# A change to a kernel

A Trainium2 kernel in raw Bass. Each change is traced through the code before it is run; then its result is given, and at the end why.

## The inputs

From the reference program:

~~~python
D_MODEL = 1024
BATCH = 1
SEQ = 256
DEPTH = 1
D_MIX = D_MODEL
ATTN_WIDTH = D_MIX // 2
HGRN_WIDTH = D_MIX - ATTN_WIDTH
ATTN_HEAD_DIM = 64
N_Q_HEADS = ATTN_WIDTH // ATTN_HEAD_DIM
N_KV_HEADS = 2
KV_WIDTH = N_KV_HEADS * ATTN_HEAD_DIM
WINDOW = 128
ATTN_BLOCK = 128
HGRN_HEAD_DIM = 128
N_HGRN_HEADS = HGRN_WIDTH // HGRN_HEAD_DIM
HGRN_CHUNK = 64
N_EXPERTS = 32
TOP_K = 4
D_EXPERT = D_MODEL
SWIGLU_LIMIT = 7.0
SWIGLU_ALPHA = 1.702
LN_EPS = 1e-5
RMS_EPS = 1e-6
DEEPNORM_ALPHA = (2.0 * DEPTH) ** 0.25
DEEPNORM_BETA = (8.0 * DEPTH) ** -0.25
IN_WIDTHS = (ATTN_WIDTH, KV_WIDTH, KV_WIDTH, HGRN_WIDTH, HGRN_WIDTH, HGRN_WIDTH, HGRN_WIDTH, HGRN_WIDTH)
IN_COLS = sum(IN_WIDTHS)
IN_SPLITS = tuple(int(c) for c in np.cumsum(IN_WIDTHS)[:-1])
kernel_name = 'hymba_swa_hgrn2_moe_encoder'
_drawn_inputs = setup_inputs
def setup_inputs(seed: int = 0) -> dict:
    key = jax.random.key(seed)
    ks = jax.random.split(key, 20)
    f32 = jnp.float32
    nrm = lambda k, shape, sc: jax.random.normal(k, shape, f32) * sc
    col_scale = jnp.concatenate([
        jnp.full((w,), sc, f32) for w, sc in zip(
            IN_WIDTHS, (1.0, 1.0, DEEPNORM_BETA, 1.0, DEEPNORM_BETA, 1.0, 1.0, 1.0))])
    return {
        'x': nrm(ks[0], (BATCH, SEQ, D_MODEL), 1.0),
        'emb_ln_g': 1.0 + nrm(ks[1], (D_MODEL,), 0.02),
        'emb_ln_b': nrm(ks[2], (D_MODEL,), 0.02),
        'w_in': nrm(ks[3], (DEPTH, D_MODEL, IN_COLS), D_MODEL ** -0.5) * col_scale,
        'attn_sink': nrm(ks[4], (DEPTH, N_Q_HEADS), 0.5),
        'hgrn_lb_logits': nrm(ks[5], (2, DEPTH + 1, HGRN_WIDTH), 0.1),
        'hgrn_norm_g': 1.0 + nrm(ks[6], (DEPTH, HGRN_WIDTH), 0.02),
        'w_out': nrm(ks[7], (DEPTH, D_MIX, D_MODEL), D_MIX ** -0.5 * DEEPNORM_BETA),
        'ln1_g': 1.0 + nrm(ks[8], (DEPTH, D_MODEL), 0.02),
        'ln1_b': nrm(ks[9], (DEPTH, D_MODEL), 0.02),
        'w_router': nrm(ks[10], (DEPTH, D_MODEL, N_EXPERTS), D_MODEL ** -0.5),
        'b_router': nrm(ks[11], (DEPTH, N_EXPERTS), 0.01),
        'w_up': nrm(ks[12], (DEPTH, N_EXPERTS, D_MODEL, 2 * D_EXPERT), D_MODEL ** -0.5),
        'b_up': nrm(ks[13], (DEPTH, N_EXPERTS, 2 * D_EXPERT), 0.01),
        'w_down': nrm(ks[14], (DEPTH, N_EXPERTS, D_EXPERT, D_MODEL), D_EXPERT ** -0.5 * DEEPNORM_BETA),
        'b_down': nrm(ks[15], (DEPTH, N_EXPERTS, D_MODEL), 0.01),
        'ln2_g': 1.0 + nrm(ks[16], (DEPTH, D_MODEL), 0.02),
        'ln2_b': nrm(ks[17], (DEPTH, D_MODEL), 0.02),
    }
def setup_inputs(seed=0):
    import zlib
    import numpy as np
    out = dict(_drawn_inputs(seed))
    spreads = {}
    factors = {'attn_sink': 4.59,
     'hgrn_norm_g': 4.64,
     'b_router': 2.935,
     'b_up': 8.0,
     'b_down': 8.0,
     'ln2_g': 2.864,
     'ln2_b': 2.874}
    for name, (base, spread) in spreads.items():
        noise = np.random.default_rng([zlib.crc32(name.encode()), seed]).standard_normal(out[name].shape)
        drawn = base * np.exp(spread * noise) if base else spread * noise
        out[name] = __import__('jax').numpy.asarray(drawn.astype(out[name].dtype))
    for name, factor in factors.items():
        out[name] = (out[name] * factor).astype(out[name].dtype)
    return out
~~~

## The kernel

This version passes the check below. Parts that the changes do not touch are left out, as marked.

~~~python
from contextlib import ExitStack
import concourse.bass as bass
from concourse import mybir
F32 = mybir.dt.float32
BF16 = mybir.dt.bfloat16
I32 = mybir.dt.int32
U32 = mybir.dt.uint32
ALU = mybir.AluOpType
ACT = mybir.ActivationFunctionType
AX_X = mybir.AxisListType.X
P = 128
TOPK = 4
WINDOW = 128
HG_CHUNK = 64
LIMIT, SIG_ALPHA = 7.0, 1.702
# ... lines 16 to 20 left out
def counted(eng, sem):
    state = {"n": 0}
    def tick(ins):
        state["n"] += 1
        ins.then_inc(sem, 1)
    def settle():
        eng.wait_ge(sem, state["n"])
# ... lines 28 to 31 left out
def encoder_layer(nc, x, emb_ln_g, emb_ln_b, w_in, attn_sink, hgrn_lb_logits, hgrn_norm_g, w_out,
                  ln1_g, ln1_b, w_router, b_router, w_up, b_up, w_down, b_down, ln2_g, ln2_b, out):
    D = x.shape[2]
    KT = D // P
    TT = x.shape[1] // P
    TOK = TT * P
    NE = w_router.shape[2]
    FF = w_down.shape[2]
# ... lines 40 to 42 left out
    HW = hgrn_norm_g.shape[1]
    NH = HW // P
    NC = TOK // HG_CHUNK
    NPASS = NE + TOK * TOPK // (SLOTS + 1) + 1
    NPASS += NPASS % 2
    UPC, DNC = KT // 2, KT // 4
    CHUNKS = UPC + DNC
    CW = 4 * FF
# ... lines 51 to 53 left out
    GI = {g[0]: n for n, g in enumerate(GROUPS)}
    UNITS = [(n, h) for n, _, w in GROUPS for h in range(w // 256)]
    UI = {u: i for i, u in enumerate(UNITS)}
    WBUF = 6
    with ExitStack() as ctx:
        def sb(name, shape, dt=F32):
            return ctx.enter_context(nc.sbuf_tensor(name, shape, dt))
        def sem(name):
            return ctx.enter_context(nc.semaphore(name))
        bank = [ctx.enter_context(nc.psum_tensor(f"bank{i}", [P, 512], F32)) for i in range(8)]
        ring = sb("ring", [P, CHUNKS, CW])
        halves = ring[:, :, :].rearrange("p c (a n) -> p (c a) n", a=2)
        wbuf = sb("wbuf", [P, WBUF // 2, 4096])
        hT = sb("hT", [P, KT, TOK])
        half = ring[:, :, :].rearrange("p c (a n) -> p (c a) n", a=4)
        def wide(i):
            return half[:, i, :]
# ... lines 71 to 80 left out
        ysb = wbuf[:, 0, 0:512]
        xT = wbuf[:, 0, 512:1024].rearrange("p (k s) -> p k s", k=KT)
        actT = wbuf[:, 0, 1024:1536]
        bup = wbuf[:, 0, 2048:3072]
        bup16 = bup.bitcast(BF16)
        braw = halves[0:3 * NE, 2, :]
        bsplit = halves[:, 3, 0:1024]
        bsplit16 = bsplit.bitcast(BF16)
        glu, lin, sig = (wbuf[:, 0, o:o + 512] for o in (1536, 3072, 3584))
        act_ = sig
        X = sb("X", [P, TT, D])
        route = hT[:, :, :].rearrange("p k n -> p (k n)")
        hot = route[:, 0:2 * TT * TOPK * NE].rearrange("p (m t j e) -> p m t j e", m=2, t=TT, j=TOPK)
        pick = route[:, 512:512 + TT * SLOTS].rearrange("p (t n) -> p t n", t=TT)
        gpick = route[:, 640:640 + TT * 2 * SLOTS].rearrange("p (t n) -> p t n", t=TT)
        keyp, gatep = (route[:, o:o + TT * NPASS].rearrange("p (t n) -> p t n", t=TT) for o in (1024, 1152))
        keyT = route[0:NE, 1280:1280 + TOK]
# ... lines 98 to 116 stand in the diff
        ones = sb("ones", [P, P])
        below = sb("below", [P, P])
        maskF = sb("maskF", [P, P])
        maskB = sb("maskB", [P, P])
        dist = sb("dist", [P, TT, TOK])
        iota_s = sb("iota_s", [P, 2, SLOTS])
        part = sb("part", [P, 1])
        epsc = sb("epsc", [P, 2])
        warm = sb("warm", [P, 1])
        normg = sb("normg", [P, HW])
        wr = sb("wr", [P, KT, NE])
        br = sb("br", [P, NE])
        sink = sb("sink", [P, HQ])
        rows = sb("rows", [32, P])
        embT = sb("embT", [P, 2, KT])
        lbt = sb("lbt", [P, 2, 2, NH])
        lb = sb("lb", [P, 2, NH])
        oml = sb("oml", [P, 2, NH])
        lbs = sb("lbs", [P, 2, NH])
        lbe = sb("lbe", [P, 2, 2, NH])
# ... lines 137 to 141 left out
        decay = sb("decay", [P, 2, NH * NC])
        ssq = sb("ssq", [P, TT, NH])
        rr = sb("rr", [P, TT, NH])
# ... lines 145 to 149 left out
        g4 = sb("g4", [P, TT, TOPK])
        gs = sb("gs", [P, TT])
        mask = sb("mask", [P, TT, NE])
        gate = sb("gate", [P, TT, NE])
        key = sb("key", [P, TT, NE])
        cnt = sb("cnt", [NE, 8])
        esel = sb("esel", [P, NPASS])
        base = sb("base", [NE, NPASS])
        plan = sb("plan", [1, NPASS + 2], I32)
        xg = dist[:, :, :].rearrange("p t n -> p (t n)")
        bsel = sb("bsel", [P, SLOTS], BF16)
        trio = sb("trio", [P, NE])
        putT = sb("putT", [P, TOK])
        names = ("x_in0 x_in1 emb_in rows_in ln1_in ln2_in par_in "
                 "wout_in bias_in braw_in bup_split bup_in zeroed consts h_ready lb_ps proj_done job_done logf_ready logf_in exps_in "
                 "k_ready var_ready std_ready zg_sig mx_ready prob_ready prob_shared rec_cat rms_std mix_half "
# ... lines 166 to 178 stand in the diff
        def two_of(name):
            return [("proj", name, 0), ("proj", name, 1)]
        STEPS = [("hT", t, i) for t in range(TT) for i in range(2)]
        STEPS += two_of("qa") + [("proj", "kv", 0)] + two_of("zf0") + two("score", 0) + two("score", 1)
        STEPS += two_of("zf1") + two("pT", 0) + two("score", 2)
        STEPS += two_of("qh") + two("pT", 1) + two("score", 3)
        STEPS += [("proj", "ih", 0), ("pv", 0, 0), ("proj", "ih", 1)] + two("pT", 2) + two("kpT", 0)
        STEPS += [("proj", "zg", 0)] + two("kpT", 1) + two("aT", 0) + two("aT", 1) + two("pT", 3)
        STEPS += [("proj", "zg", 1), ("pv", 1, 0), ("kv", 0, 0), ("kv", 1, 0)]
        STEPS += [("kv", 0, 1), ("kv", 1, 1), ("mix", 1, (0, 0)), ("kv", 0, 2), ("kv", 1, 2), ("mix", 1, (0, 1))]
        STEPS += [("o", 0, 0), ("mix", 0, (0, 0)), ("mix", 0, (0, 1)), ("catT", 2, 0), ("o", 1, 0)]
        STEPS += [("mix", 0, (1, 0)), ("catT", 3, 0), ("mix", 0, (1, 1)), ("mix", 1, (1, 0)), ("mix", 1, (1, 1))]
        STEPS += two("x1T", 0) + [("logit", 0, 0)] + two("x1T", 1) + [("logit", 1, 0)]
        jobs = [x for x in STEPS if x[0] not in ("proj", "mix", "logit")]
        J = {j: n for n, j in enumerate(jobs)}
        def job_is_done(eng, j):
# ... lines 195 to 198 left out
            return bank[J[j] % 4]
        def read(ins, j):
            ins.then_inc(job_read[J[j] % 4], 1)
        def proj_bank(name, i):
            return bank[4 + 2 * (GI[name] % 2) + i]
        def kpt(d):
            return hg[d]["Dl"].rearrange("p (t n) -> p t n", t=TT)
        def a_of(d):
            return hg[d]["A"][:, 0:TT * NH * HG_CHUNK].rearrange("p (t h n) -> p t h n", t=TT, h=NH)
        def unit_is_done(eng, name, half=1):
            eng.wait_ge(s["proj_done"], UI[name, half if (name, 1) in UI else 0] + 1)
        def tiles_of(ap, c):
            return ap.rearrange("p (h c n) -> p c h n", h=2, c=2)[:, c]
        def pair(name, c):
            return proj_bank(name, c)[:, :].rearrange("p (h n) -> p h n", h=2)
        def chunk_of(d, i):
# ... lines 215 to 237 stand in the diff
                sp.dma_start(X[:, t, :], x_v[:, t, :]).then_inc(s[f"x_in{t}"], 16)
            for u, (name, h) in enumerate(UNITS):
                if u == WBUF:
                    for i in range(3):
                        sp.dma_start(braw[i * NE:(i + 1) * NE, :], b_up[0]).then_inc(s["braw_in"], 16)
                if u >= WBUF:
                    sp.wait_ge(s["proj_done"], u - WBUF + 1)
                if u == 2:
                    for i, v in enumerate((emb_ln_g, emb_ln_b)):
                        sp.dma_start(lnp[:, i, :], v.partition_broadcast(P)).then_inc(s["emb_in"], 16)
                c0 = GROUPS[GI[name]][1] + 256 * h
                sp.dma_start(w_raw(u).rearrange("p (k n) -> p k n", k=KT),
                             w_in_v[:, :, c0:c0 + 256]).then_inc(win_in[u % WBUF], 16)
            sp.wait_ge(s["proj_done"], 8)
            sp.wait_ge(s["bup_split"], 7)
            sp.dma_start(bup, bsplit).then_inc(s["bup_in"], 16)
            sp.wait_ge(s["proj_done"], len(UNITS) - 3)
            for g in range(NG):
                sp.dma_start(wbuf[g * DH:(g + 1) * DH, 1, :].rearrange("p (k n) -> p k n", k=QPG),
                             w_out[0][g * QPG * DH:(g + 1) * QPG * DH, :].rearrange("(k p) n -> p k n", p=DH)).then_inc(s["wout_in"], 16)
            sp.wait_ge(s["proj_done"], len(UNITS) - 1)
            sp.dma_start(wbuf[:, 2, :].rearrange("p (k n) -> p k n", k=4), w_out_v[:, 4:8, :]).then_inc(s["wout_in"], 16)
            for t in range(TT):
                job_is_read(sp, ("pv", t, 0))
            sp.dma_start(lnp[:, 0, :], ln1_g[0].partition_broadcast(P)).then_inc(s["ln1_in"], 16)
            sp.dma_start(lnp[:, 1, :], ln1_b[0].partition_broadcast(P)).then_inc(s["ln1_in"], 16)
            for n in (0, 2, 3):
                load_chunk(sp, n)
            sp.wait_ge(s["mix_half"], TT)
            load_chunk(sp, 6)
            sp.wait_ge(s["job_done"], J["o", 1, 0] + 1)
# ... lines 269 to 287 stand in the diff
                e = sp.value_load(plan[0:1, bass.ds(p, 1)], min_val=0, max_val=NE - 1)
                for c in range(CHUNKS):
                    sp.wait_ge(s["chunk_used"], p * CHUNKS + c + 1 - CHUNKS)
                    load_chunk(sp, FIXED * CHUNKS + c, e)
            for i, v in enumerate((ln2_g, ln2_b)):
                sp.dma_start(lnp[:, i, :], v[0].partition_broadcast(P)).then_inc(s["ln2_in"], 16)
            for t in range(TT):
                for n in range(2):
                    w = slice(n * D // 2, (n + 1) * D // 2)
                    sp.wait_ge(s["y_normed"], 2 * t + n + 1)
                    sp.dma_start(out_v[:, t, w], X[:, t, w]).then_inc(s["stored"], 16)
            sp.wait_ge(s["stored"], 16 * 2 * TT)
        @block.gpsimd
        def _(pool):
            link, _, _, _ = counted(pool, s["pool_step"])
# ... lines 303 to 306 left out
            link(g.memset(ident[:, :], 0.0))
            const(g.affine_select(out=ident[:, :], in_=ident[:, :], compare_op=ALU.not_equal, fill=1.0, base=0,
# ... lines 309 to 320 left out
            link(g.iota(dist[:, :, :], pattern=[[-P, TT], [1, TOK]], base=0, channel_multiplier=-1,
                        allow_small_or_imprecise_dtypes=True))
            link(g.affine_select(out=dist[:, :, :], in_=dist[:, :, :], compare_op=ALU.is_ge, fill=FAR,
                                 base=WINDOW, pattern=[[P, TT], [-1, TOK]], channel_multiplier=1))
            const(g.affine_select(out=dist[:, :, :], in_=dist[:, :, :], compare_op=ALU.is_ge, fill=-FAR,
                            base=WINDOW, pattern=[[-P, TT], [1, TOK]],
# ... lines 327 to 334 left out
            second, third = slice(NE, 2 * NE), slice(2 * NE, 3 * NE)
# ... lines 336 to 348 left out
        def _(act):
# ... lines 350 to 385 left out
            def sig_gate(d):
                name = f"zf{d}"
                unit_is_done(act, name)
                tick(a.activation(tiles_of(hg[d]["k"], 0), pair(name, 0), ACT.Sigmoid))
                a.activation(tiles_of(hg[d]["k"], 1), pair(name, 1), ACT.Sigmoid).then_inc(proj_read[GI[name]], 1)
# ... lines 391 to 400 left out
            def probs(b):
                act.wait_ge(s["mx_ready"], b + 1)
                for j in range(QPG):
                    sc = score[b % 2][:, j * TOK:(j + 1) * TOK]
# ... lines 405 to 427 left out
            tick(a.copy(tiles_of(q4, 0), pair("qa", 0)))
            a.copy(tiles_of(q4, 1), pair("qa", 1)).then_inc(proj_read[GI["qa"]], 1)
# ... lines 430 to 450 left out
            for t in range(TT):
                job_is_done(act, ("o", t, 0))
                for h in range(NH):
                    w = slice(h * P, (h + 1) * P)
                    ins = a.activation(scanm[:, t * HW + h * P:t * HW + (h + 1) * P], job_bank(("o", t, 0))[:, w], ACT.Square,
                                       accum_out=ssq[:, t, h:h + 1])
                    tick(ins)
                settle()
                a.activation(rr[:, t, :], ssq[:, t, :], ACT.Sqrt, bias=epsc[:, 1:2], scale=1.0 / P).then_inc(s["rms_std"], 1)
                if t == 0:
                    job_is_done(act, ("catT", 2, 0))
                    read(a.copy(hT[:, 4:8, 0:P], job_bank(("catT", 2, 0))[:, :].rearrange("p (k n) -> p k n", k=4)),
                         ("catT", 2, 0))
            ln_std(1, 0)
            turned("x1T", 0, 0)
            turned("x1T", 0, 1)
            ln_std(1, 1)
            turned("x1T", 1, 0)
            preload(ACT.Exp)
            act.wait_ge(s["top_ready"], 1)
# ... lines 471 to 479 stand in the diff
            def expert_pass(p, last=False):
                for n in range(2):
                    act.wait_ge(s["glu_ready"], 2 * p + n + 1)
                    w = slice(n * 256, n * 256 + 256)
                    a.activation(sig[:, w], glu[:, w], ACT.Sigmoid, scale=SIG_ALPHA).then_inc(s["sig_ready"], 1)
                if last:
# ... lines 486 to 497 stand in the diff
            act.wait_ge(s["bias_in"], 32)
            act.sem_inc(s["put_ready"], 1)
            act.sem_inc(s["y_ready"], 1)
            last_pass = act.value_load(plan[0:1, NPASS + 1:NPASS + 2], min_val=NE - 1, max_val=NPASS - 2)
            expert_pass(0)
            with act.Fori(1, last_pass) as p:
                expert_pass(p)
            expert_pass(last_pass, last=True)
            for t in range(TT):
                ln_std(2, t)
        @block.vector
        def _(dve):
            v = nc.vector
            link, tick, settle, vstate = counted(dve, s["dve_step"])
            def norm_stats(src, t):
                for h in range(2):
                    tick(v.bn_stats(st[:, t, h, :], src[:, t, h * 512:(h + 1) * 512]))
# ... lines 515 to 542 left out
            v.tensor_tensor(lbe[:, :, :, :], lbt[:, :, :, :],
                            lbs[:, :, :].unsqueeze(2).broadcast_to([P, 2, 2, NH]), ALU.subtract).then_inc(s["lbm_ready"], 1)
            dve.wait_ge(s["consts"], CONSTS)
            link(v.tensor_tensor(trio[:, :], ident[:, 0:NE], ident[:, NE:2 * NE], ALU.add))
            link(v.tensor_tensor(trio[:, :], trio[:, :], ident[:, 2 * NE:3 * NE], ALU.add))
# ... lines 548 to 560 left out
            for g in range(NG):
                for o in range(2):
                    tick(v.tensor_copy(kpad[o * DH:(o + 1) * DH, g, o, :], proj_bank("kv", 0)[g * DH:(g + 1) * DH, 0:TOK]))
            tick(v.tensor_copy(va[:, :, :], proj_bank("kv", 1)[:, 0:TOK].rearrange("p (t n) -> p t n", t=TT)))
            settle()
            dve.sem_inc(proj_read[GI["kv"]], 1)
            def cseq(ap):
                return ap.rearrange("p (c n) -> p c n", n=HG_CHUNK)
            def gates(d):
                dve.wait_ge(proj_read[GI[f"zf{d}"]], 1)
                B = hg[d]
                for h in range(NH):
                    w = slice(h * TOK, (h + 1) * TOK)
# ... lines 574 to 576 left out
            def rescaled(d):
                B = hg[d]
                dve.wait_ge(s["logf_in"], d + 1)
                way = slice(None, None, -1) if d else slice(None)
                link(v.tensor_tensor_scan(B["C"][:, way], scanm, B["C"][:, way], 0.0, ALU.mult, ALU.add))
                last, ref = (HG_CHUNK - 1, HG_CHUNK // 2) if d == 0 else (0, HG_CHUNK - 1 - HG_CHUNK // 2)
                C3 = cseq(B["C"])
                shape = [P, NH * NC, HG_CHUNK]
                v.tensor_tensor(cseq(B["A"]), C3, C3[:, :, ref:ref + 1].broadcast_to(shape),
                                ALU.subtract).then_inc(s["exps_in"], 1)
                v.tensor_tensor(cseq(B["Dl"]), C3[:, :, last:last + 1].broadcast_to(shape), C3,
                                ALU.subtract).then_inc(s["exps_in"], 1)
            def q_in():
                unit_is_done(dve, "qh")
                tick(v.tensor_copy(tiles_of(qhT, 0), pair("qh", 0)))
                tick(v.tensor_copy(tiles_of(qhT, 1), pair("qh", 1)))
                settle()
                dve.sem_inc(proj_read[GI["qh"]], 1)
            def scaled(d):
                B = hg[d]
                dve.wait_ge(s["k_ready"], 4 * d + 4)
                last = HG_CHUNK - 1 if d == 0 else 0
                tick(v.tensor_copy(decay[:, d, :], cseq(B["qe"])[:, :, last]))
# ... lines 600 to 605 left out
            def scores(b):
# ... lines 607 to 609 left out
                for h in range(2):
                    job_is_done(dve, ("score", b, h))
                    for q in range(2):
                        head = g * QPG + 2 * q + h
                        slope = 2.0 ** (-8.0 * (head + 1) / HQ)
                        ins = v.scalar_tensor_tensor(
                            out=score[b % 2][:, (2 * q + h) * TOK:(2 * q + h + 1) * TOK], in0=dist[:, t, :],
                            scalar=slope * DH ** 0.5, in1=job_bank(("score", b, h))[:, q * TOK:(q + 1) * TOK],
# ... lines 618 to 629 left out
            def shared(b):
# ... lines 631 to 634 left out
                v.tensor_tensor(sc, sc, rden[:, b % 2, :].unsqueeze(2).broadcast_to([P, QPG, TOK]),
                                ALU.mult).then_inc(s["prob_shared"], 1)
            def masked(d):
                for t in range(TT):
                    job_is_done(dve, ("aT", d, t))
                    read(v.copy_predicated(a_of(d)[:, t, :, :],
                                           (maskF, maskB)[d][:, 0:HG_CHUNK].bitcast(I32).unsqueeze(1).broadcast_to([P, NH, HG_CHUNK]),
                                           job_bank(("aT", d, t))[:, 0:NH * HG_CHUNK].rearrange("p (h n) -> p h n", h=NH)),
                         ("aT", d, t))
            def states(d, i):
# ... lines 645 to 648 left out
                else:
                    job_is_read(dve, ("kv", d, i - 1))
                    for h in range(NH):
                        w = slice(h * P, (h + 1) * P)
# ... lines 653 to 655 left out
                        if h < NH - 1:
# ... lines 657 to 686 left out
            dve.sem_inc(proj_read[GI["zg"]], 1)
# ... lines 688 to 690 left out
            for t in range(TT):
                dve.wait_ge(s["rms_std"], t + 1)
                link(v.reciprocal(rr[:, t, :], rr[:, t, :]))
                for h in range(NH):
# ... lines 695 to 699 left out
                dve.sem_inc(s["rec_cat"], 1)
                dve.sem_inc(job_read[J["o", t, 0] % 4], 1)
# ... lines 702 to 711 left out
            for t in range(TT):
                for n in range(2):
                    dve.wait_ge(s["mix_done"], 2 * t + n + 1)
                    w = slice(n * 512, n * 512 + 512)
# ... lines 716 to 721 left out
                for n in range(2):
                    w = slice(n * 512, n * 512 + 512)
# ... lines 724 to 734 left out
            dve.sem_inc(s["top_ready"], 1)
# ... lines 736 to 748 left out
            for t in range(TT):
                v.tensor_scalar(pick[:, t, :], iota_s[:, 0, :], key[:, t, 0:1], None, ALU.is_equal).then_inc(s["picked"], 1)
            v.tensor_copy(bsel[:, :], trio[:, 0:1].broadcast_to([P, SLOTS])).then_inc(s["picked"], 1)
# ... lines 752 to 761 left out
            for i in range(1, TOK // SLOTS):
# ... lines 763 to 766 left out
            tick(v.tensor_copy(keyT, bank[5][0:NE, 0:TOK]))
            for c in range(2):
                tick(v.tensor_copy(putT[c * SLOTS:c * SLOTS + NE, :], bank[5][0:NE, TOK:2 * TOK]))
# ... lines 770 to 780 left out
            dve.sem_inc(s["sel_ready"], 1)
            tick(v.tensor_scalar(ident_a[:, :], ident[:, :], DEEP_ALPHA, None, ALU.mult))
# ... lines 783 to 791 left out
            dve.sem_inc(s["plan_read"], 1)
            done = vstate["n"]
            def expert_pass(p, here, following, last=False):
                dve.wait_ge(s["put_ps"], p + 1)
                for t in range(TT):
                    v.tensor_scalar(gpick[:, t, :], iota_s[:, :, :].rearrange("p a n -> p (a n)"),
                                    keyp[:, t, here], gatep[:, t, here],
                                    ALU.is_equal, ALU.mult).then_inc(s["picked"], 1)
                dve.wait_ge(s["gath_done"], p + 1)
                dve.wait_ge(s["chunk_used"], p * CHUNKS + 1)
                for t in range(0 if last else TT):
                    v.tensor_scalar(pick[:, t, :], iota_s[:, 0, :], keyp[:, t, following], None,
                                    ALU.is_equal).then_inc(s["picked"], 1)
                if not last:
                    v.tensor_copy(bsel[:, :], esel[:, following].broadcast_to([P, SLOTS])).then_inc(s["picked"], 1)
                for n in range(2):
                    dve.wait_ge(s["chunk_used"], p * CHUNKS + UPC)
# ... lines 809 to 822 stand in the diff
            expert_pass(0, slice(0, 1), slice(1, 2))
            last_pass = dve.value_load(plan[0:1, NPASS + 1:NPASS + 2], min_val=NE - 1, max_val=NPASS - 2)
            with dve.Fori(1, last_pass) as p:
                expert_pass(p, bass.ds(p, 1), bass.ds(p + 1, 1))
            expert_pass(last_pass, bass.ds(last_pass, 1), None, last=True)
            _, t3, s3, _ = counted(dve, s["tail_step"])
            dve.wait_ge(s["ln2_in"], 32)
            for t in range(TT):
                for n in range(2):
                    dve.wait_ge(s["scat_done"], 2 * t + n + 1)
                    t3(v.bn_stats(st[:, t, n, :], bank[4 + 2 * t + n][:, :]))
                s3()
                v.bn_aggr(mv[:, t, :], st[:, t, :, :]).then_inc(s["var_ready"], 1)
            for t in range(TT):
                dve.wait_ge(s["var_ready"], 2 * TT + t + 1)
                for n in range(2):
                    w = slice(n * 512, n * 512 + 512)
# ... lines 840 to 844 left out
                for n in range(2):
                    w = slice(n * 512, n * 512 + 512)
# ... lines 847 to 849 left out
        def _(pe):
            mm = nc.tensor.matmul
            tr = nc.tensor.transpose
            pe.wait_ge(s["consts"], IDENT_CONSTS)
            def turn(b, src, tiles):
                for n, (t, k) in enumerate(tiles):
                    ins = tr(b[:, n * P:(n + 1) * P], src[:, t, k * P:(k + 1) * P], ident[:, :])
                return ins
            def keep_warm(b, n):
                for _ in range(n):
                    mm(b[:, 0:P], ident[:, :], ident[:, :], start=True, stop=True)
            WARM = {("hT", 0, 0): 14, ("x1T", 1, 0): 3, ("x1T", 1, 1): 4}
            def project(name, half):
                u, g = UI[name, half], GI[name]
                if half == 0 and g == 1:
                    pe.wait_ge(s["lbm_ready"], 1)
                if half == 0 and g >= 2:
# ... lines 867 to 875 left out
                tiles = [slice(i * P, (i + 1) * P) for i in range(2)]
                side_by = slice(half * 256, half * 256 + 256)
                if name in ("zf0", "zf1", "qh", "qa"):
                    ins = products([(proj_bank(name, c)[:, side_by], tiles[c], slice(0, TOK)) for c in range(2)])
                elif name == "kv":
                    products([(proj_bank(name, 0)[:, 0:TOK], tiles[0], slice(0, TOK))])
                    for t in range(TT):
                        ins = products([(proj_bank(name, 1)[:, tiles[t]], tiles[1], tiles[t])], columns=False)
                else:
                    ins = products([(proj_bank(name, t)[:, side_by], slice(0, 256), tiles[t]) for t in range(TT)],
                                   columns=False)
                ins.then_inc(s["proj_done"], 1)
            def mix_out(t, part_, n):
# ... lines 889 to 897 left out
                for k in range(4 * part_, 4 * part_ + 4):
                    ins = mm(bank[4 + 2 * t + n][:, :], (attT if part_ == 0 else hT)[:, k, t * P:(t + 1) * P],
                             wbuf[:, 1 + k // 4, (k % 4) * D + n * 512:(k % 4) * D + (n + 1) * 512],
# ... lines 901 to 903 left out
                elif n == 1:
                    ins.then_inc(s["mix_half"], 1)
            def chunk_rows(c):
                return slice(HG_CHUNK * (c % 2), HG_CHUNK * (c % 2) + HG_CHUNK)
            def recur(o, t):
                for d in range(2):
                    job_is_read(pe, ("aT", d, t))
                for h in range(NH):
                    w = slice(h * P, (h + 1) * P)
# ... lines 913 to 920 left out
                for h in range(NH):
                    w = slice(h * P, (h + 1) * P)
                    for n, (d, i) in enumerate(across):
                        c = chunk_of(d, i)
                        final = h == NH - 1 and all(chunk_of(*x) % 2 != c % 2 for x in across[n + 1:])
                        ins = mm(o[chunk_rows(c), w], hg[d]["qe"][:, h * TOK + c * HG_CHUNK:h * TOK + (c + 1) * HG_CHUNK],
                                 S(d, i - 1)[:, w], start=False, stop=final)
                return ins
            def scores_of(b):
                t, g = BATCH[b]
                for q in range(2):
                    for i in range(2):
                        r = slice(i * DH, (i + 1) * DH)
                        ins = mm(job_bank(("score", b, i))[:, q * TOK:(q + 1) * TOK], qaT[r, g * 2 + q, t * P:(t + 1) * P],
# ... lines 935 to 937 left out
            def chunk_states(i):
                for h in range(NH):
                    w = slice(h * P, (h + 1) * P)
                    for d in range(2):
# ... lines 942 to 944 left out
                        if h == NH - 1:
                            ins.then_inc(s["job_done"], 1)
            for step in STEPS:
# ... lines 948 to 975 left out
                if step == ("hT", 1, 0):
                    pe.wait_ge(s["rows_in"], 48)
                    tr(bank[7][:, 0:32], rows[:, :], ident[0:32, 0:32]).then_inc(s["lb_ps"], 1)
# ... lines 979 to 981 left out
                elif kind == "x1T":
                    pe.wait_ge(s["x1_ready"], 2 * d + i + 1)
                    ins = turn(b, X, [(d, 4 * i + k) for k in range(4)])
                elif kind == "catT":
                    pe.wait_ge(s["rec_cat"], d - 1)
                    ins = turn(b, rec, [(d - 2, k) for k in range(4)])
                elif kind == "score":
# ... lines 989 to 993 left out
                elif kind == "pT":
                    pe.wait_ge(s["prob_shared"], d + 1)
                    for q in range(2):
                        for kt in range(TT):
                            src = score[d % 2][:, (2 * i + q) * TOK + kt * P:(2 * i + q) * TOK + (kt + 1) * P]
                            ins = tr(b[:, q * TOK + kt * P:q * TOK + (kt + 1) * P], src, ident[:, :])
                elif kind == "pv":
# ... lines 1001 to 1008 left out
                elif kind == "kpT":
                    pe.wait_ge(s["kpT_ready"], d + 1)
                    for h in range(NH):
                        ins = tr(b[:, h * P:(h + 1) * P], hg[d]["kp"][:, h * TOK + i * P:h * TOK + (i + 1) * P], ident[:, :])
                elif kind == "aT":
                    pe.wait_ge(s["aT_ready"], 2 * d + 2)
                    for h in range(NH):
                        for c in (0, 1):
                            w = slice(h * TOK + (2 * i + c) * HG_CHUNK, h * TOK + (2 * i + c + 1) * HG_CHUNK)
                            ins = mm(b[chunk_rows(c), h * HG_CHUNK:(h + 1) * HG_CHUNK], hg[d]["krel"][:, w], hg[d]["qrel"][:, w],
                                     start=True, stop=True)
                elif kind == "kv":
# ... lines 1021 to 1025 left out
                elif kind == "o":
# ... lines 1027 to 1037 left out
            def places():
                pe.wait_ge(s["gate_ready"], 1)
                pe.wait_ge(s["ex_ready"], 1)
                for t in range(TT):
                    tr(bank[5][0:NE, t * P:(t + 1) * P], key[:, t, :], ident[:, :])
                    tr(bank[5][0:NE, TOK + t * P:TOK + (t + 1) * P], gate[:, t, :], ident[:, :])
                mm(bank[7][0:NE, 1:2], below[0:NE, 0:NE], cnt[:, 4:5], start=True, stop=True).then_inc(s["route_done"], 1)
            def passes():
                pe.wait_ge(s["sel_ready"], 1)
                for t in range(TT):
                    w = slice(t * P, (t + 1) * P)
                    o = slice(128 + t * NPASS, 128 + (t + 1) * NPASS)
                    mm(bank[6][:, o], keyT[:, w], esel[0:NE, :], start=True, stop=False)
                    mm(bank[6][:, o], ones[0:NE, :], base[:, :], start=False, stop=True)
                    mm(bank[6][:, 256 + t * NPASS:256 + (t + 1) * NPASS], putT[0:NE, w], esel[0:NE, :], start=True, stop=True)
                mm(bank[4][0:1, 0:NPASS], part[0:NE, 0:1], esel[0:NE, :], start=True, stop=True)
                mm(bank[4][0:1, NPASS:NPASS + 1], cnt[:, 4:5], ones[0:NE, 0:1], start=True, stop=True).then_inc(s["plan_ps"], 1)
            def gather():
                for t in range(TT):
                    for c in range(2):
                        ins = mm(bank[0][c * SLOTS:(c + 1) * SLOTS, :], pick[:, t, :], X[:, t, c * 512:(c + 1) * 512],
                                 start=(t == 0), stop=(t == TT - 1))
                ins.then_inc(s["gath_done"], 1)
# ... lines 1061 to 1067 stand in the diff
                    r = slice((q % 2) * SLOTS, (q % 2 + 1) * SLOTS)
                    ins = mm(bank[4 + q][:, :], putT[r, (q // 2) * P:(q // 2 + 1) * P], ysb[r, :], start=start, stop=last)
                    if last:
                        ins.then_inc(s["scat_done"], 1)
            def residual():
# ... lines 1073 to 1091 stand in the diff
                            ins = mm(bank[n][c * SLOTS:(c + 1) * SLOTS, :], xT[:, k, :],
                                     wk[:, o:o + 512], start=(k == 0), stop=(k == KT - 1))
                    if k % 2 == 1:
                        ins.then_inc(s["chunk_used"], 1)
                    if k == 0:
                        if isinstance(p, int) and p == 0:
                            places()
                            pe.wait_ge(s["bup_in"], 16)
                        for n in range(2):
                            for c in range(2):
                                mm(bank[n][c * SLOTS:(c + 1) * SLOTS, :], bsel[:, :],
                                   bup16[:, c * FF + n * 512:c * FF + (n + 1) * 512], start=False, stop=False)
                    if isinstance(p, int) and (p, k) == (0, 4):
                        passes()
                    if last and k == 3:
                        put_back(p)
            def put_back(p):
                if isinstance(p, int) and p == 0:
                    pe.wait_ge(s["plan_read"], 1)
                pe.wait_ge(s["y_ready"], p + 1)
                pe.wait_ge(s["put_ready"], p + 1)
                scatter(start=isinstance(p, int) and p == 0)
                if isinstance(p, int) and p == RESIDUAL:
                    residual()
            def expert_pass(p, last=False):
                hidden(p, last)
                if not last:
                    put_back(p)
                pe.wait_ge(s["picked"], NPICK * p + TT + 1 + TT)
                for t in range(TT):
                    ins = tr(bank[2][:, t * P:(t + 1) * P], gpick[:, t, :], ident[:, :])
# ... lines 1123 to 1150 stand in the diff
            keep_warm(bank[0], 4)
            pe.wait_ge(s["picked"], TT + 1)
            gather()
            pe.sem_inc(s["put_ps"], 1)
            keep_warm(bank[1], 3)
            gather_turned(0)
# ... lines 1157 to 1164 stand in the diff
                expert_pass(p)
            expert_pass(last_pass, last=True)
            pe.wait_ge(s["y_ready"], npass + 1)
            pe.wait_ge(s["put_ready"], npass + 1)
            scatter(last=True)
_INS = ['x', 'emb_ln_g', 'emb_ln_b', 'w_in', 'attn_sink', 'hgrn_lb_logits', 'hgrn_norm_g', 'w_out', 'ln1_g', 'ln1_b',
        'w_router', 'b_router', 'w_up', 'b_up', 'w_down', 'b_down', 'ln2_g', 'ln2_b']
_OUTS = [((1, 256, 1024), 'float32')]
def kernel(**inputs):
    import numpy as _np
    import concourse.bacc as _bacc
    from concourse import mybir as _mybir
    from concourse.bass_utils import run_bass_kernel_spmd as _run
    nc = _bacc.Bacc("TRN2", target_bir_lowering=False, num_devices=1)
    arrays, args = {}, []
    for name in _INS:
# ... lines 1181 to 1183 left out
    for i, (shape, dtype) in enumerate(_OUTS):
# ... lines 1185 to 1190 left out
~~~

## The check

Each version is built for the chip and then run in the instruction-level simulator with its race detector on. The run must end, and the outputs must be finite and agree with the reference within bounds. A version can fail by a data race, a semaphore race, a deadlock, NaN or inf, wrong values, a read of memory that it has not written, or a refusal by the build. The simulator fills memory that was never written with NaN and refuses most reads of bytes that still belong to an earlier tile.

## Change 1, to the kernel above

~~~diff
--- before.py
+++ after.py
@@ -98,19 +98,21 @@
         dlt = route[0:NE, 1536:1536 + 3 * NPASS].rearrange("p (i n) -> p i n", i=3)
         def w_raw(u):
             return wbuf[:, u % WBUF // 2, u % 2 * 2048:(u % 2 + 1) * 2048]
-        lncat = sb("lncat", [P, 2 * TT * D])
+        tail_mem = sb("tail_mem", [P, 4 * NH * TOK + 2 * TT * D])
+        lncat = tail_mem[:, 4 * NH * TOK:]
         lnp = lncat[:, 0:2 * D].rearrange("p (i n) -> p i n", i=2)
         kpad = lnp[:, 0, :].rearrange("p (g o n) -> p g o n", g=NG, o=2)
         attT = lncat[:, 2 * D:3 * D].rearrange("p (k n) -> p k n", n=TOK)
         rec = lncat[:, 3 * D:4 * D].rearrange("p (t n) -> p t n", t=TT)
-        mixa = sb("mixa", [P, 4 * NH * TOK])
+        mixa = tail_mem[:, 0:4 * NH * TOK]
         qhT = mixa[:, 0:1024]
         ih = mixa[:, 3072:4096].rearrange("p (t n) -> p t n", t=TT)
         gz = mixa[:, 2048:3072].rearrange("p (t n) -> p t n", t=TT)
         qaT = mixa[:, 1024:2048].rearrange("p (j n) -> p j n", j=HQ // 2)
-        side = [wbuf[:, 1, :], mixa[:, :], wbuf[:, 2, :], lncat[:, :]]
-        BUFS = CHUNKS + len(side)
+        BUFS = CHUNKS + 4
         FIXED = NE - 2
+        DOUBLE = 3 * CHUNKS
+        FINE = (UPC - 1, CHUNKS - 1)
         va = sb("va", [P, TT, P])
         ident = sb("ident", [P, P])
         ident_a = sb("ident_a", [P, P])
@@ -166,13 +168,14 @@
                  "mix_done hT_params x1_ready logit_done top_ready g4_ready mask_ready gate_ready "
                  "rank_done ex_ready route_done key_ready sel_ready plan_ps plan_ready lbm_ready lb_exp "
                  "kpT_ready aT_ready S_ready chunk_used picked put_ps gath_done xg_ready xT_ps actT_ps "
-                 "scat_done plan_read put_ready xT_ready actT_ready y_ready glu_ready sig_ready act_ready "
+                 "scat_done plan_read put_ready xT_ready actT_ready y_ready glu_ready lin_ready sig_ready act_ready "
                  "y_normed stored dve_step act_step pool_step tail_step").split()
         s = {n: sem(n) for n in names}
         win_in = [sem(f"win_in{i}") for i in range(WBUF)]
         proj_read = [sem(f"proj_read{i}") for i in range(len(GROUPS))]
         job_read = [sem(f"job_read{i}") for i in range(4)]
         chunk_in = [sem(f"chunk_in{i}") for i in range(BUFS)]
+        half_in = [sem(f"half_in{i}") for i in range(len(FINE))]
         BATCH = [(t, g) for t in range(TT) for g in range(NG)]
         def two(kind, b):
             return [(kind, b, 0), (kind, b, 1)]
@@ -215,23 +218,39 @@
             return i if d == 0 else NC - 1 - i
         w_in_v = w_in[0].rearrange("(k p) n -> p k n", p=P)
         w_out_v = w_out[0].rearrange("(k p) n -> p k n", p=P)
-        up_v = w_up[0].rearrange("e (j p a) n -> e j p (a n)", p=P, a=2)
+        up_v = w_up[0].rearrange("e (j p a) n -> e j p (a n)", p=P, a=4)
         dn_v = w_down[0].rearrange("e (i p a) n -> e i p (a n)", p=P, a=4)
         x_v = x[0].rearrange("(t p) n -> p t n", p=P)
         out_v = out[0].rearrange("(t p) n -> p t n", p=P)
         block = ctx.enter_context(nc.Block())
-        def buffer(n):
+        ring8, wbuf8 = (m[:, :, :].rearrange("p c n -> p (c n)") for m in (ring, wbuf))
+        def buffer(n, units=1):
             b = n % BUFS
-            return ring[:, b, :] if b < CHUNKS else side[b - CHUNKS]
+            home, at = (ring8, b) if b < CHUNKS else (wbuf8, b - CHUNKS + 1) if b < CHUNKS + 2 else (tail_mem, b - CHUNKS - 2)
+            return home[:, at * CW:(at + units) * CW]
+        def joined(n):
+            return DOUBLE <= n < FIXED * CHUNKS and n % CHUNKS < UPC
+        landed, seen = {}, [0] * BUFS
+        for n in range(FIXED * CHUNKS):
+            by = (n - n % 2 if joined(n) else n) % BUFS
+            seen[by] += not (joined(n) and n % 2)
+            landed[n] = (by, 16 * seen[by])
         def load_chunk(sp, n, e=None):
             c = n % CHUNKS
-            if e is None:
-                src = (up_v[n // CHUNKS, c] if c < UPC else dn_v[n // CHUNKS, c - UPC])
-            elif c < UPC:
-                src = up_v[bass.ds(e, 1), c].rearrange("a p n -> (a p) n")
+            if c >= UPC:
+                src = dn_v[n // CHUNKS, c - UPC] if e is None else dn_v[bass.ds(e, 1), c - UPC].rearrange("o p n -> (o p) n")
             else:
-                src = dn_v[bass.ds(e, 1), c - UPC].rearrange("o p n -> (o p) n")
-            sp.dma_start(buffer(n), src).then_inc(chunk_in[n % BUFS], 16)
+                w = slice(c % 2 * CW, (c % 2 + 1) * CW)
+                src = up_v[n // CHUNKS, c // 2, :, w] if e is None else \
+                    up_v[bass.ds(e, 1), c // 2, :, w].rearrange("o p n -> (o p) n")
+            if n < FIXED * CHUNKS or c not in FINE:
+                sp.dma_start(buffer(n), src).then_inc(chunk_in[n % BUFS], 16)
+                return
+            for i, there in enumerate((chunk_in[c], half_in[FINE.index(c)])):
+                w = slice(i * CW // 2, (i + 1) * CW // 2)
+                sp.dma_start(buffer(n)[:, w], src[:, w]).then_inc(there, 16)
+        def load_two(sp, n):
+            sp.dma_start(buffer(n, 2), up_v[n // CHUNKS, n % CHUNKS // 2]).then_inc(chunk_in[n % BUFS], 16)
         @block.sync
         def _(sp):
             for t in range(TT):
@@ -269,19 +288,24 @@
             for n in (4, 5):
                 load_chunk(sp, n)
             sp.wait_ge(s["rec_cat"], TT)
-            for n in (1, 7):
+            for n in (1, 8):
                 load_chunk(sp, n)
             sp.wait_ge(s["zeroed"], 1)
             for c in range(2):
                 sp.dma_start(ysb[c * SLOTS:c * SLOTS + NE, :], b_down[0][:, c * 512:(c + 1) * 512]).then_inc(s["bias_in"], 16)
             sp.wait_ge(s["mix_done"], 2 * TT)
-            load_chunk(sp, 8)
+            load_chunk(sp, 7)
             sp.wait_ge(s["job_done"], J["catT", 3, 0] + 1)
             sp.wait_ge(s["x1_ready"], 2 * TT)
             load_chunk(sp, 9)
             for n in range(BUFS, (FIXED + 1) * CHUNKS):
-                sp.wait_ge(s["chunk_used"], n - BUFS + 1)
-                load_chunk(sp, n)
+                if joined(n):
+                    if n % 2 == 0:
+                        sp.wait_ge(s["chunk_used"], n + 1 - BUFS + 1)
+                        load_two(sp, n)
+                else:
+                    sp.wait_ge(s["chunk_used"], n - BUFS + 1)
+                    load_chunk(sp, n)
             sp.wait_ge(s["plan_ready"], 3)
             npass = sp.value_load(plan[0:1, NPASS:NPASS + 1], min_val=NE, max_val=NPASS - 1)
             with sp.Fori(NE - 1, npass) as p:
@@ -471,9 +495,10 @@
             for t in range(TT):
                 a.activation(g4[:, t, :], m8[:, t, 0:TOPK], ACT.Exp, bias=nm0[:, t:t + 1],
                              accum_out=gs[:, t:t + 1]).then_inc(s["g4_ready"], 1)
-            def tokens_in(p):
+            def tokens_out(p):
                 act.wait_ge(s["gath_done"], p + 1)
                 a.copy(xg, bank[0][:, :]).then_inc(s["xg_ready"], 1)
+            def tokens_in(p):
                 act.wait_ge(s["xT_ps"], p + 1)
                 a.copy(xT.rearrange("p (c i) s -> p i c s", c=2),
                        bank[1][:, :].rearrange("p (i c s) -> p i c s", i=4, c=2)).then_inc(s["xT_ready"], 1)
@@ -486,12 +511,15 @@
                     preload(ACT.Sqrt)
                 act.wait_ge(s["put_ps"], p + 2)
                 a.copy(putT[:, :], bank[2][:, 0:TOK]).then_inc(s["put_ready"], 1)
+                if not last:
+                    tokens_out(p + 1)
                 act.wait_ge(s["actT_ps"], p + 1)
                 a.copy(actT, bank[3][:, :]).then_inc(s["actT_ready"], 1)
                 if not last:
                     tokens_in(p + 1)
                 act.wait_ge(s["chunk_used"], (p + 1) * CHUNKS)
                 a.copy(ysb, bank[2][:, :]).then_inc(s["y_ready"], 1)
+            tokens_out(0)
             tokens_in(0)
             preload(ACT.Sigmoid)
             act.wait_ge(s["plan_ready"], 3)
@@ -809,14 +837,14 @@
                     pair = bank[n][:, :].rearrange("p (f two) -> p f two", two=2)
                     w = slice(n * 256, n * 256 + 256)
                     v.tensor_scalar(glu[:, w], pair[:, :, 0], LIMIT, None, ALU.min).then_inc(s["glu_ready"], 1)
-                    v.tensor_scalar(lin[:, w], pair[:, :, 1], LIMIT, -LIMIT, ALU.min, ALU.max).then_inc(s["dve_step"], 1)
+                    v.tensor_scalar(lin[:, w], pair[:, :, 1], LIMIT, -LIMIT, ALU.min, ALU.max).then_inc(s["lin_ready"], 1)
                 for n in range(2):
                     w = slice(n * 256, n * 256 + 256)
-                    dve.wait_ge(s["dve_step"], done + 4 * p + 2 + n)
+                    dve.wait_ge(s["lin_ready"], 2 * p + n + 1)
                     dve.wait_ge(s["glu_ready"], 2 * p + n + 1)
                     v.scalar_tensor_tensor(out=lin[:, w], in0=lin[:, w], scalar=1.0, in1=glu[:, w],
                                            op0=ALU.add, op1=ALU.mult).then_inc(s["dve_step"], 1)
-                    dve.wait_ge(s["dve_step"], done + 4 * p + 3 + n)
+                    dve.wait_ge(s["dve_step"], done + 2 * p + n + 1)
                     dve.wait_ge(s["sig_ready"], 2 * p + n + 1)
                     v.tensor_tensor(act_[:, w], lin[:, w], sig[:, w], ALU.mult).then_inc(s["act_ready"], 1)
             dve.wait_ge(s["plan_ready"], 3)
@@ -1061,7 +1089,7 @@
             def gather_turned(p):
                 pe.wait_ge(s["xg_ready"], p + 1)
                 for i in range(4):
-                    ins = tr(bank[1][:, i * P:(i + 1) * P], xg[:, i // 2 * 256 + i % 2:(i // 2 + 1) * 256:2], ident[:, :])
+                    ins = tr(bank[1][:, i * P:(i + 1) * P], xg[:, i::4], ident[:, :])
                 ins.then_inc(s["xT_ps"], 1)
             def scatter(start=False, last=False):
                 for q in range(4):
@@ -1073,19 +1101,21 @@
                 for q in range(4):
                     mm(bank[4 + q][:, :], ident_a[:, :], X[:, q // 2, (q % 2) * 512:(q % 2 + 1) * 512], start=False, stop=False)
             NPICK, RESIDUAL = 2 * TT + 1, 1
-            def weights(p, c):
+            def weights(p, c, half=0):
                 if isinstance(p, int):
-                    n = p * CHUNKS + c
-                    pe.wait_ge(chunk_in[n % BUFS], 16 * (n // BUFS + 1))
-                else:
-                    n = FIXED * CHUNKS + c
-                    pe.wait_ge(chunk_in[n % BUFS], 16 * p + 16)
-                return buffer(n)
+                    if half == 0:
+                        by, count = landed[p * CHUNKS + c]
+                        pe.wait_ge(chunk_in[by], count)
+                    return buffer(p * CHUNKS + c)
+                if half == 0:
+                    pe.wait_ge(chunk_in[c], 16 * p + 16)
+                elif c in FINE:
+                    pe.wait_ge(half_in[FINE.index(c)], 16 * p + 16)
+                return buffer(FIXED * CHUNKS + c)
             def hidden(p, last):
                 pe.wait_ge(s["xT_ready"], p + 1)
                 for k in range(KT):
-                    if k % 2 == 0:
-                        wk = weights(p, k // 2)
+                    wk = weights(p, k // 2, k % 2)
                     for n in range(2):
                         for c in range(2):
                             o = k % 2 * 2 * FF + c * FF + n * 512
@@ -1123,28 +1153,31 @@
                 ins.then_inc(s["put_ps"], 1)
                 if last:
                     keep_warm(bank[3], 12)
+                if not last:
+                    pe.wait_ge(s["picked"], NPICK * p + 2 * TT + 2 + TT)
+                    pe.wait_ge(s["glu_ready"], 2 * p + 1)
+                    pe.wait_ge(s["lin_ready"], 2 * p + 1)
+                    gather()
                 pe.wait_ge(s["act_ready"], 2 * p + 2)
                 for i in range(4):
                     ins = tr(bank[3][:, i * P:(i + 1) * P], act_[:, i::4], ident[:, :])
                 ins.then_inc(s["actT_ps"], 1)
                 if not last:
-                    pe.wait_ge(s["picked"], NPICK * p + 2 * TT + 2 + TT)
-                    gather()
+                    gather_turned(p + 1)
                 else:
                     keep_warm(bank[0], 4)
                 pe.wait_ge(s["actT_ready"], p + 1)
                 pe.wait_ge(s["put_ready"], p + 2)
                 for i in range(DNC):
-                    wk = weights(p, UPC + i)
                     for a in range(4):
+                        if a % 2 == 0:
+                            wk = weights(p, UPC + i, a // 2)
                         at = a * P + i * SLOTS
                         for c in range(2):
                             ins = mm(bank[2][c * SLOTS:(c + 1) * SLOTS, :], actT[:, at:at + SLOTS],
                                      wk[:, a * D + c * 512:a * D + (c + 1) * 512],
                                      start=(i == 0 and a == 0), stop=(i == DNC - 1 and a == 3))
                     ins.then_inc(s["chunk_used"], 1)
-                    if i == 0 and not last:
-                        gather_turned(p + 1)
             for t in range(TT):
                 for hh in range(2):
                     job_is_read(pe, ("x1T", t, hh))
@@ -1157,8 +1190,10 @@
             keep_warm(bank[0], 3)
             for p in range(FIXED):
                 expert_pass(p)
-            for n in range(FIXED * CHUNKS, (FIXED + 1) * CHUNKS):
-                pe.sem_inc(chunk_in[n % BUFS], 16 * (FIXED - n // BUFS))
+            for c in range(CHUNKS):
+                pe.sem_inc(chunk_in[c], 16 * (FIXED - seen[c]))
+            for there in half_in:
+                pe.sem_inc(there, 16 * FIXED)
             npass = pe.value_load(plan[0:1, NPASS:NPASS + 1], min_val=NE, max_val=NPASS - 1)
             last_pass = pe.value_load(plan[0:1, NPASS + 1:NPASS + 2], min_val=NE - 1, max_val=NPASS - 2)
             with pe.Fori(FIXED, last_pass) as p:
~~~

### Trace

1. Hunks in order.
 - `tail_mem` [P, 8192] replaces `lncat` and `mixa`. `side` goes. `DOUBLE = 18` and `FINE = (3, 5)` are new.
 - `lin_ready` and two `half_in` semaphores are added.
 - `up_v` uses a=4. `buffer`, `joined`, `landed`, `load_chunk` and `load_two` are new or rewritten.
 - SP swaps chunks 7 and 8 at start and loads pairs from n=18.
 - ACT: `tokens_out` is split from `tokens_in` and moved ahead of the actT copy.
 - DVE: the lin clamp counts on `lin_ready`, so the `dve_step` counts change.
 - PE: `xg[:, i::4]`, `weights(p, c, half)`, `gather()` before the `act_ready` wait, `gather_turned(p + 1)` before the down products, and new top-up increments.

2. Constants: KT=8, TT=2, TOK=256, NH=4, FF=1024, UPC=4, DNC=2, CHUNKS=6, CW=4096, BUFS=10, FIXED=30. The products with `c * SLOTS` fill 128 rows, so SLOTS=64. `tail_mem` has 4096+4096 columns, the sum of the two old tensors, so space does not grow. `mixa` is columns 0:4096 and `lncat` is 4096:8192.

3. Does `buffer` match the old homes?
 - b=0..5 are ring slots. b=6 and b=7 give wbuf at=1 and 2. b=8 and b=9 give tail_mem at=0 (mixa) and 1 (lncat).
 - Formerly b=7 was mixa and b=8 was wbuf 2. The SP order swaps too: 8 loads after `rec_cat`, where mixa was filled before, and 7 after `mix_done`, when w_out in `wbuf[:, 2, :]` has been consumed. Each region keeps its old guard.

4. Pairs: can `buffer(n, 2)` straddle two tensors? The n given to `load_two` is even, so b is 0, 2, 4, 6 or 8. b=4 covers ring 4 and 5, b=6 covers wbuf 1 and 2, b=8 covers both tail halves. The width is 8192, and `up_v[e, j]` is [128, 8192]. The shapes agree.

5. Reuse of a pair's buffers.
 - n=18 waits `chunk_used` >= 18+1-10+1 = 10, so chunks 8 and 9 are consumed. Middle n=90 waits 82, so chunks 80 and 81 are consumed. PE can always reach that count, since it needs only chunks below n.
 - n=180 waits 171; buffer 0 last held 170, with 171 in buffer 1. n=181 waits 172. Covered.

6. `landed` counts.
 - Chunk 8 gives `seen[8]`=1. Joined 18 gives 2, and 19 maps to (8, 32), the same value. One DMA adds 16, so 32 means the whole pair has landed.
 - Can a later load meet the second chunk's wait? For pair 18/19, load 28 (28%6=4, unjoined) increments `chunk_in[8]`, but only after `chunk_used` >= 19, which follows PE's wait for 32 at chunk 18. The wait for chunk 19 was already met, and no partial counts of two DMAs mix. The Trainium skill warns about two in-flight DMAs sharing a semaphore; here they are separated by PE's wait and the `chunk_used` chain.

7. Layout of up weights. Chunk c takes j=c//2 and columns (c%2)*4096 onward, so for k=2c+k%2 partition r holds row (k//4)*512+4r+k%4.
 - Gather puts x[s, c*512+col] at row c*64+s. `xg[:, i::4]` transposes to bank[1][r, i*128+c*64+s] = x[s, c*512+4r+i].
 - `tokens_in` writes k=c*4+i. So xT[r, k, s] is column (k//4)*512+4r+k%4, which matches. The stride-4 slice has 128 columns, the transpose width.
 - Bias and down layout are not affected.

8. Fine chunks. For n=183 and 185, `chunk_in[c]` covers columns 0:2048 and `half_in` covers 2048:4096.
 - k=6 reads offset 0:2048 and k=7 reads 2048 on, after `elif c in FINE`. Down i=1: a=0,1 read the first half; a=2 asks for half 1.
 - c=0,1,2,4 arrive whole on `chunk_in[c]`, and 180%10=0 makes n%BUFS equal c.

9. Top-ups. At p=30 PE waits 16*31=496 on `chunk_in[c]`. It holds 16*seen[c] + 16*(30-seen[c]) = 480, plus 16 from load 180+c.
 - `seen[1]` is n=1, 11, 41, 71, 101, 131, 161, so 7, topped by 368. Each half semaphore gets 480+16.
 - No proper subset of those increments reaches 496. At p=31 the count is 512, and SP reissues only after `chunk_used` >= 31*6+c-5, which follows PE's waits on both halves.
 - Whether `sem_inc` takes an immediate of 480 (192 before) the Trainium skill does not say. Left open.

10. Early gather: does it overwrite bank[0] under DVE? It writes bank[0] for p+1, whose readers are the glu and lin clamps of n=0. PE waits `glu_ready` 2p+1 and `lin_ready` 2p+1. Pass 0 waits 1 and 1, pass 15 waits 31 and 31. DVE is a strict FIFO and each count comes from one instruction kind, so the first increment of the pass meets it. DVE may still be reading bank[1], which gather does not touch.
 - `picked`: 3 at the start plus 5 per pass gives 5p+8, equal to NPICK*p+2*TT+2+TT. Both pick writes are landed.

11. bank[1] and xg. `gather_turned(p+1)` follows the `act_ready` 2p+2 wait. That needs the n=1 product, which waited `lin_ready` 2p+2 and `glu_ready` 2p+2, so reads of bank[1] are over. ACT's previous bank[1] read ended by `xT_ready` p+1, waited in `hidden`.
 - xg is overwritten by `tokens_out(p+1)` after ACT passed `xT_ps` p+1, completion of the earlier transposes.
 - xT is overwritten after `xT_ps` p+2, behind all `hidden(p)` products; matmuls complete in program order.
 - `hidden(p+1)` restarts bank[0] and bank[1] only after `xg_ready` p+2 and `xT_ready` p+2.

12. Could the new order lock? ACT: two sigmoids, `put_ps` p+2, `gath_done` p+2, `actT_ps` p+1, `xT_ps` p+2. PE: put transposes, gather, act transposes (needs sigmoids, already issued ahead on ACT), then `xg_ready` p+2, then xT transposes. Both lists agree. Gather's DVE needs precede `act_ready`. On the last pass ACT skips both token steps and PE skips both gathers.

13. DVE counts. Each pass now adds 2 to `dve_step`; after product n it is done+2p+n+1, exactly the wait. `lin_ready` 2p+n+1 orders clamp before product on the same half. The next pass's lin write sits behind `chunk_used` (p+1)*6+4, after `act_ready`.

14. Tail: `ln2` loads go into buffer 9, last used by chunk 179. The dynamic SP loop starts at p=31 and runs at least once because npass >= 32, and it waits for 181. Three extra semaphores stay within the 256 on the core, of which some are reserved, by the printed name lists. Left-out uses of `mixa` and `lncat` cannot be seen; both remain sliceable views with their old widths.

15. No fault follows from printed lines. The riskiest new access is the early `gather()` into bank[0], closed by `pe.wait_ge(s["lin_ready"], 2 * p + 1)` beside the `glu_ready` wait. The residue is the larger immediate and unseen lines. The forecast is that the version passes.

Verdict before the run: it passes the check (chance of passing: 88 in 100).

### Result

The version passed the check. It also gave the right result on a Trainium2 chip.

## Why change 1 passed

A near version failed with a semaphore race:

~~~text
SemaphoreRace: PE (I-4780) waits for semaphore $194 chunk_in3 >= 976, which can be met by SP (I-349) (incremented it to 144) and also by SP (I-350) (incremented it to 160): on hardware the wait may pass after either.
~~~

From that version to this one:

~~~diff
--- before.py
+++ after.py
@@ -176,4 +176,5 @@
         job_read = [sem(f"job_read{i}") for i in range(4)]
         chunk_in = [sem(f"chunk_in{i}") for i in range(BUFS)]
+        half_in = [sem(f"half_in{i}") for i in range(len(FINE))]
         BATCH = [(t, g) for t in range(TT) for g in range(NG)]
         def two(kind, b):
@@ -230,8 +231,4 @@
         def joined(n):
             return DOUBLE <= n < FIXED * CHUNKS and n % CHUNKS < UPC
-        def pieces(n):
-            if n >= FIXED * CHUNKS and n % CHUNKS in FINE:
-                return slice(0, CW // 2), slice(CW // 2, CW)
-            return (slice(0, CW),)
         landed, seen = {}, [0] * BUFS
         for n in range(FIXED * CHUNKS):
@@ -247,6 +244,10 @@
                 src = up_v[n // CHUNKS, c // 2, :, w] if e is None else \
                     up_v[bass.ds(e, 1), c // 2, :, w].rearrange("o p n -> (o p) n")
-            for w in pieces(n):
-                sp.dma_start(buffer(n)[:, w], src[:, w]).then_inc(chunk_in[n % BUFS], 16)
+            if n < FIXED * CHUNKS or c not in FINE:
+                sp.dma_start(buffer(n), src).then_inc(chunk_in[n % BUFS], 16)
+                return
+            for i, there in enumerate((chunk_in[c], half_in[FINE.index(c)])):
+                w = slice(i * CW // 2, (i + 1) * CW // 2)
+                sp.dma_start(buffer(n)[:, w], src[:, w]).then_inc(there, 16)
         def load_two(sp, n):
             sp.dma_start(buffer(n, 2), up_v[n // CHUNKS, n % CHUNKS // 2]).then_inc(chunk_in[n % BUFS], 16)
@@ -1107,8 +1108,8 @@
                         pe.wait_ge(chunk_in[by], count)
                     return buffer(p * CHUNKS + c)
-                if c in FINE:
-                    pe.wait_ge(chunk_in[c], 32 * p + 16 + 16 * half)
-                elif half == 0:
+                if half == 0:
                     pe.wait_ge(chunk_in[c], 16 * p + 16)
+                elif c in FINE:
+                    pe.wait_ge(half_in[FINE.index(c)], 16 * p + 16)
                 return buffer(FIXED * CHUNKS + c)
             def hidden(p, last):
@@ -1191,5 +1192,7 @@
                 expert_pass(p)
             for c in range(CHUNKS):
-                pe.sem_inc(chunk_in[c], (32 if c in FINE else 16) * FIXED - 16 * seen[c])
+                pe.sem_inc(chunk_in[c], 16 * (FIXED - seen[c]))
+            for there in half_in:
+                pe.sem_inc(there, 16 * FIXED)
             npass = pe.value_load(plan[0:1, NPASS:NPASS + 1], min_val=NE, max_val=NPASS - 1)
             last_pass = pe.value_load(plan[0:1, NPASS + 1:NPASS + 2], min_val=NE - 1, max_val=NPASS - 2)
~~~

The easiest place to break is the split load of chunks 3 and 5 in the runtime passes, where two DMAs fill one buffer with nothing ordering them.

In the near version both halves increment `chunk_in[c]`, and PE waits `32 * p + 16 + 16 * half`. At p=30, half 0 that is 976. PE's top-up for c=3 is 960 - 16*8 = 832, since `seen[3]` is 8, so 144 of SP's increments are needed. SP had 128 before; the first half DMA brings it to 144 and the second to 160. The message names exactly these two increments as able to meet the wait. PE could then multiply by a first half that has not landed.

The passing version gives the halves separate semaphores: `for i, there in enumerate((chunk_in[c], half_in[FINE.index(c)]))`. Each then gains one 16 per pass. PE waits 16*31 = 496 on each, above a topped-up 480, and only the intended DMA can supply the rest. SP issues the next load of a chunk only after `chunk_used` shows that chunk consumed.

The deciding rule is in the message and in the Trainium skill's DMA page: DMAs in flight on one semaphore need not finish in issue order, so each that is waited for separately needs its own. The near version on a chip: not run.

The trace in hindsight. The forecast was right. Steps 8 and 9 decided it: they place columns 0:2048 on `chunk_in[c]` and the rest on `half_in`, then show that 480 plus one load's 16 is the only way to 496. Recounted, `seen[1]` is 7 and its top-up 368, as stated. The open doubt in step 9 about an immediate of 480 is settled by the check and the chip run. Step 14's remark on unseen uses of `mixa` and `lncat` rested on left-out lines; the pass shows no harm from them.

To carry over. When one buffer's load is split into DMAs that are in flight together and waited for separately, check that each part has its own semaphore, and that top-ups leave every wait needing exactly that part's increment.
